# A change to a kernel

A Trainium2 kernel in raw Bass. Each change is traced through the code before it is run; then its result is given, and at the end why.

## The inputs

From the reference program:

~~~python
D_MODEL = 1024
BATCH = 1
SEQ = 256
DEPTH = 2
DEC_BATCH = 8
DEC_SEQ = 1
PAST_LEN = 2048
PAGE_SIZE = 128
D_CONV = D_MODEL
CONV_W = 3
N_HEADS = 4
D_MLSTM = 2 * D_MODEL
DV = D_MLSTM // N_HEADS
DK = DV // 2
D_QK = N_HEADS * DK
CHUNK = 64
D_FF = 2816
EPS = 1e-6
IN_SIZES = (D_CONV, D_CONV, D_CONV, D_QK, D_QK, D_MLSTM, D_MLSTM, N_HEADS, N_HEADS, D_MODEL, D_MODEL)
IN_COLS = 3 * D_CONV + 2 * D_QK + 2 * D_MLSTM + 2 * N_HEADS + 2 * D_MODEL
kernel_name = 'gated_conv_mlstm_macaron_step'
_drawn_inputs = setup_inputs
def setup_inputs(seed: int = 0) -> dict:
    key = jax.random.key(seed)
    ks = jax.random.split(key, 24)
    nrm = lambda k, shp, s: jax.random.normal(k, shp, jnp.float32) * s
    gain = lambda k, shp: 1.0 + 0.05 * jax.random.normal(k, shp, jnp.float32)
    return {
        'x_prompt': nrm(ks[0], (BATCH, SEQ, D_MODEL), 1.0),
        'x_sample': nrm(ks[1], (DEC_BATCH, DEC_SEQ, D_MODEL), 1.0),
        'state_conv': nrm(ks[2], (DEPTH, DEC_BATCH, CONV_W - 1, D_CONV), 1.0),
        'state_mlstm_c': nrm(ks[3], (DEPTH, DEC_BATCH, N_HEADS, DK, DV), 1.0),
        'state_mlstm_n': nrm(ks[4], (DEPTH, DEC_BATCH, N_HEADS, DK), 1.0),
        'state_mlstm_m': nrm(ks[5], (DEPTH, DEC_BATCH, N_HEADS), 1.0),
        'g_ffn1': gain(ks[6], (DEPTH, D_MODEL)),
        'w_ffn1_gu': nrm(ks[7], (DEPTH, D_MODEL, 2 * D_FF), D_MODEL ** -0.5),
        'w_ffn1_down': nrm(ks[8], (DEPTH, D_FF, D_MODEL), D_FF ** -0.5),
        'g_mix': gain(ks[9], (DEPTH, D_MODEL)),
        'w_in': nrm(ks[10], (DEPTH, D_MODEL, IN_COLS), D_MODEL ** -0.5),
        'w_conv': nrm(ks[11], (DEPTH, CONV_W, D_CONV), CONV_W ** -0.5),
        'b_igate': nrm(ks[12], (DEPTH, N_HEADS), 0.1),
        'b_fgate': jnp.linspace(3.0, 6.0, N_HEADS, dtype=jnp.float32) + nrm(ks[13], (DEPTH, N_HEADS), 0.1),
        'g_head': gain(ks[14], (DEPTH, D_MLSTM)),
        'w_proj_a': nrm(ks[15], (DEPTH, D_CONV, D_MODEL), D_CONV ** -0.5),
        'w_proj_b': nrm(ks[16], (DEPTH, D_MLSTM, D_MODEL), D_MLSTM ** -0.5),
        'w_out': nrm(ks[17], (DEPTH, D_MODEL, D_MODEL), D_MODEL ** -0.5),
        'g_ffn2': gain(ks[18], (DEPTH, D_MODEL)),
        'w_ffn2_gu': nrm(ks[19], (DEPTH, D_MODEL, 2 * D_FF), D_MODEL ** -0.5),
        'w_ffn2_down': nrm(ks[20], (DEPTH, D_FF, D_MODEL), D_FF ** -0.5),
        'g_final': gain(ks[21], (D_MODEL,)),
    }
def setup_inputs(seed=0):
    import zlib
    import numpy as np
    out = dict(_drawn_inputs(seed))
    spreads = {}
    factors = {'g_head': 2.923}
    for name, (base, spread) in spreads.items():
        noise = np.random.default_rng([zlib.crc32(name.encode()), seed]).standard_normal(out[name].shape)
        drawn = base * np.exp(spread * noise) if base else spread * noise
        out[name] = __import__('jax').numpy.asarray(drawn.astype(out[name].dtype))
    for name, factor in factors.items():
        out[name] = (out[name] * factor).astype(out[name].dtype)
    return out
~~~

## The kernel

This version passes the check below. Parts that the changes do not touch are left out, as marked.

~~~python
import concourse.bass as bass
from concourse import mybir
from contextlib import ExitStack
F32 = mybir.dt.float32
F32R = mybir.dt.float32r
ACT = mybir.ActivationFunctionType
ALU = mybir.AluOpType
P = 128
DEPTH = 2
D = 1024
NP, NS = 256, 8
T = NP + NS
H, DK, DV = 4, 256, 512
# ... lines 14 to 17 left out
VT_TILES = H * DV // P
VPH = DV // P
KPH = DK // P
GATE_COL = 3 * D + 2 * H * DK + 2 * H * DV
# ... lines 22 to 29 left out
FFN_CHUNKS = C_DOWN + DOWN_CHUNKS * DOWN_GROUPS
FFN_GROUPS = 2 * FFN_PAIRS + DOWN_GROUPS
UNIT_GROUPS = D // GW
C_IN = FFN_CHUNKS
C_PA = C_IN + 11 * UNIT_GROUPS * 2
# ... lines 35 to 38 left out
G_IN = FFN_GROUPS
G_PA = G_IN + 11 * UNIT_GROUPS
G_PB = G_PA + 4
G_WO = G_PB + 4
# ... lines 43 to 48 stand in the diff
SCRATCH = 2048
AHEAD = 3
U_GB, U_GC, U_XA, U_Q, U_K, U_V, U_O = 0, 1, 2, 3, 4, 5, 7
ORDER_G = {name: G_IN + UNIT_GROUPS * n for n, name in enumerate(["q", "k", "v0", "v1", "gc", "xa", "gb", "o0", "o1", "ga", "gm"])}
# ... lines 53 to 56 left out
def build_program(nc, x_prompt, x_sample, state_conv, state_c, state_n, state_m, g_ffn1, w_gu1, w_dn1,
                  g_mix, w_in, w_conv, b_i, b_f, g_head, w_pa, w_pb, w_out, g_ffn2, w_gu2, w_dn2, g_final,
                  y_prompt, y_sample, conv_p, c_p, n_p, m_p, conv_s, c_s, n_s, m_s):
    with ExitStack() as ctx:
        def sb(name, shape, dt=F32):
            return ctx.enter_context(nc.sbuf_tensor(name, shape, dt))
        def sem(name):
            return ctx.enter_context(nc.semaphore(name))
        X = sb("residual", [P, KT, T])
        A_h = sb("operand_hi", [P, KT, T], F32R)
        A_l = sb("operand_lo", [P, KT, T], F32R)
        wide = sb("wide_operand", [P, M_TILE + 2 * KT, T], F32R)
# ... lines 69 to 71 left out
        v_rows = wide[:, 2 * VT_TILES:2 * VT_TILES + 8, :].rearrange("p a t -> p (a t)")[:, 0:H * DV]
        QK = sb("q_k", [P, 2 * KT, T])
        GA, GM = QK[:, 0:KT, :], QK[:, KT:2 * KT, :]
        VH = sb("v_heads", [P, VT_TILES, T])
        k_tok = sb("k_tokens", [P, 2, H * DK])
        v_tok = sb("v_tokens", [P, 2, H * DV])
        U = sb("conv_input", [P, KT, T])
        C = [sb(f"c_state{i}", [P, KPH, DV]) for i in range(2)] + \
            [v_tok[:, i // 2, (i % 2) * KPH * DV:(i % 2 + 1) * KPH * DV].rearrange("p (a b) -> p a b", a=KPH) for i in range(4)]
# ... lines 81 to 83 left out
        act_tmp = sb("act_tmp", [P, 2, T])
        val = sb("value_tmp", [P, 2, T])
        val2 = sb("value_tmp2", [P, 2, T])
        sq = sb("squares", [P, 2, T])
        sq_sum = sb("square_sums", [P, 2, T])
        rstd = sb("rstd", [P, T])
        stage = sb("stage", [P, 2, DV])
        ident = sb("identity", [P, P])
        ones = sb("ones", [P, P])
# ... lines 93 to 104 left out
        n_old = sb("n_old", [NS * H, DK])
        small = sb("small_transposed", [P, SM_END])
        q_s = sb("q_samples", [P, H, KPH, NS])
        wk_s = sb("wk_samples", [P, H, KPH, NS])
        n_new = sb("n_new", [P, KPH, H, NS])
        qn = sb("q_times_n", [P, KPH, H, NS])
# ... lines 111 to 115 left out
        np_col = sb("n_prompt_columns", [P, H * KPH])
        head_den = sb("head_denominators", [P, 2, H])
        head_ms = sb("head_square_columns", [P, 2, H])
        head_f = sb("head_factors", [P, 2, H])
        ps = ctx.enter_context(nc.psum_tensor("psum", [P, 8, 512], F32))
        V_BANK, S_BANK, T_BANK = 4, 5, 6
# ... lines 122 to 128 stand in the diff
        gate_f = U[0:H, 0, :]
        gate_mn = U[0:H, 1, :]
        gate_na = U[0:H, 2, :]
# ... lines 132 to 136 left out
        gate_i = sq[0:H, 0, :]
        s_inter = sq[0:H, 1, 0:NS]
        conv_rows = VH[0:2 * NS, 0:4, :].rearrange("p a t -> p (a t)")[:, 0:D]
        aw = VH[0:H, 12:15, 0:NP]
        rstd_sq = sq_sum[:, 0:1, :]
        rstd_2 = rstd[:, :].rearrange("p (a t) -> p a t", a=1).broadcast_to([P, 2, T])
        aw_t = small[:, SM_AW:SM_S].rearrange("p (kind st h) -> p kind st h", kind=3, st=2)
        s_bc = small[:, SM_S:SM_N].rearrange("p (h kind b) -> p h kind b", h=H, kind=3)
        n_t = small[:, SM_N:SM_CV].rearrange("p (kt b h) -> p kt b h", kt=KPH, b=NS)
# ... lines 146 to 152 left out
        y_rms = ps[:, S_BANK, 0:3]
        y_scale = head_f[:, :, :].rearrange("p a h -> p (a h)")[:, 0:3]
        y_rows = VH[:, 0:12, :].rearrange("p a t -> p (a t)")[:, 0:3 * D].rearrange("p (s d) -> p s d", s=3)
        pair = [ps[:, 0:2, 0:T], ps[:, 2:4, 0:T]]
        num_s = ps[:, S_BANK, 0:P].rearrange("p (h v b) -> p h v b", h=H, v=VPH)
# ... lines 158 to 161 left out
        np_ps = ps[:, S_BANK, 176:176 + H * KPH]
        npt_ps = ps[0:H * KPH, S_BANK, 256:256 + P]
# ... lines 164 to 179 left out
        sums_ready = sem("sums_ready")
        norm_sum = sem("norm_sum")
# ... lines 182 to 221 left out
        tail_copied = sem("tail_copied")
        c_loaded = [sem(f"c_loaded{i}") for i in range(6)]
        c_stored = [sem(f"c_stored{i}") for i in range(6)]
# ... lines 225 to 230 stand in the diff
        hs_root = sem("sample_root")
        ya_hi = sem("convolution_operand_hi")
        b_ready = sem("gated_heads_ready")
# ... lines 234 to 240 left out
        n_stored = sem("n_stored")
        n_read = sem("n_stores_read")
# ... lines 243 to 248 left out
        def own_step(eng):
            eng.sem_inc(passed, 1)
        def par_loads(eng, l0, l1):
            for i in range(l0, l1):
# ... lines 253 to 257 left out
        def _(sp):
            def load(l, c, slot, dst, src):
                sp.wait_ge(split_lo, l * CHUNKS + c + 1)
                own_step(sp)
                sp.dma_start(dst, src).then_inc(w_loaded[slot], 16)
            def rows_of(w, l, k0, n, col):
                return w[bass.ds(l, 1), k0 * P:(k0 + n) * P, bass.ds(col, GW)].rearrange(
# ... lines 265 to 278 left out
            def unit(l, c0, col):
                for j in range(8):
                    load(l, c0 + j, j % SLOTS, to(j % SLOTS), rows_of(w_in, l, CK * (j % 2), CK, col + GW * (j // 2)))
# ... lines 282 to 306 left out
        def _(pool):
# ... lines 308 to 316 left out
            for s in (x_ready, chunk_done, *pair_free, *tr_free, *c_stored, *stage_stored, n_stored, m_stored, c_new, b_ready):
                pool.sem_inc(s, 1)
            with pool.Fori(0, DEPTH) as l:
                pool.wait_ge(chunk_done, 1 + l * CHUNKS)
                own_step(pool)
                pool.memset(wg_h.bitcast(F32), 0.0)
                pool.memset(wg_l.bitcast(F32), 0.0).then_inc(wg_zero, 1)
                pool.wait_ge(chunk_done, 1 + l * CHUNKS + C_IN)
                own_step(pool)
                pool.memset(v_rows[:, :].bitcast(F32), 0.0).then_inc(v_zero, 1)
                def load_c(n, s, stores, b, h):
                    pool.wait_ge(num_done, l * (NS * H) + (n + (1 if s < 2 else -1)))
                    pool.wait_ge(c_stored[s], 1 + l * (16 * PER_SLOT[s]) + stores * 16)
                    pool.dma_start(C[s][:, :, :], state_c[bass.ds(l, 1), b, bass.ds(h, 1)].rearrange(
                        "x y (kt p) v -> p (x y kt) v", p=P)).then_inc(c_loaded[s], 16)
# ... lines 332 to 334 left out
                own_step(pool)
# ... lines 336 to 348 left out
            return (T_BANK, T_BANK + 1, V_BANK, S_BANK)[t] if t < 4 else T_BANK + t % 2
        def token_dst(t):
            n, dst = (t - 4, k_tok) if t < 8 else (t - 8, v_tok)
# ... lines 352 to 357 stand in the diff
        def _(act):
            def ahead(l, c, j):
                act.wait_ge(chunk_done, 1 + l * CHUNKS + c)
# ... lines 361 to 371 left out
            def squares(l, q, ready=None):
# ... lines 373 to 376 left out
                if q >= 2:
                    act.wait_ge(sums_ready, l * (3 * NORMS) + (n // 4 * 3 + q - 1))
                dst = sq if q else sq_sum
                act.activation(dst[:, :, :], X[:, 2 * q:2 * q + 2, :], ACT.Square).then_inc(sq_ready, 1)
            def operand_his(l, q, off):
                for f in range(2):
                    k = 2 * q + f
                    ins = act.activation(A_h[:, k, :], X[:, k, :], ACT.Copy, scale=par[:, bass.ds(l * PARS + (off + k), 1)])
                ins.then_inc(operand_hi, 1)
            def norm_root_of(l, n):
                act.wait_ge(norm_sum, l * NORMS + (n + 1))
                act.activation(rstd[:, :], ps[:, 7, 0:T], ACT.Sqrt, bias=eps[:, 0:1], scale=1.0 / D).then_inc(norm_root, 1)
            def ffn(l, which, c0, g0, norm, off):
                def pair_of(i, first):
                    for j in range(4):
# ... lines 392 to 394 left out
                        if j == 2:
                            act.wait_ge(pair_free[0], 1 + l * (GROUPS // 2) + (i + (g0 // 2 + 1)))
                            act.activation(act_tmp[:, :, :], act_tmp[:, :, :], ACT.Silu).then_inc(gate_done, 1)
                    act.wait_ge(pair_free[1], 1 + l * (GROUPS // 2) + (i + (g0 // 2 + 1)))
                    act.activation(G_h[:, bass.ds(i * 2, 2), :], val[:, :, :], ACT.Copy).then_inc(hidden_hi, 1)
# ... lines 400 to 423 left out
            with act.Fori(0, DEPTH) as l:
                def l1(c=0):
                    return l + (1 + c)
# ... lines 427 to 434 left out
                act.dma_start(n_old[:, :], state_n[bass.ds(l, 1)].rearrange("a b h k -> (a b h) k")).then_inc(small_loaded, 16)
                act.dma_start(m_old[:, :], state_m[bass.ds(l, 1)].rearrange("a b h -> h (a b)"), allow_slow_non_contiguous=True).then_inc(small_loaded, 16)
                act.wait_ge(prep_tr, 4)
                act.dma_start(conv_rows, state_conv[bass.ds(l, 1)].rearrange("a b j d -> (a b j) d")).then_inc(small_loaded, 16)
                act.dma_start(wg[:, :, :], w_in[bass.ds(l, 1), :, GATE_COL:GATE_COL + 2 * H].rearrange(
                    "a (k p) n -> p (a k) n", p=P)).then_inc(small_loaded, 16)
                act.dma_start(conv_s[bass.ds(l, 1), :, 0, :], state_conv[bass.ds(l, 1), :, 1, :]).then_inc(small_loaded, 16)
                ffn(l, 0, 0, 0, 0, PAR_MIX)
                def unit(c0, evac, sample=lambda g, s: None, last=lambda g: None):
                    for g in range(4):
                        for j in range(2):
                            sample(g, j)
                            ahead(l, c0 + 2 * g + j, 2 * g + j)
                        if evac:
                            evac(g)
                        last(g)
                def gate_weights(g):
                    if g == 1:
                        act.wait_ge(wg_zero, l1())
# ... lines 454 to 458 left out
                def gate_part(g):
                    if g == 0:
                        act.wait_ge(gate_exp_in, l1())
                        act.activation(gate_ex, gate_na, ACT.Exp)
                        act.drain()
                        act.activation(gate_ln, gate_ex, ACT.Ln, bias=ones[0:H, 0:1]).then_inc(gate_log, 1)
                    if g == 2:
                        act.wait_ge(gate_rows, l1())
# ... lines 467 to 477 left out
                def scale_c(n, s, stores, b, h):
                    act.wait_ge(c_loaded[s], l * (16 * PER_SLOT[s]) + (stores * 16 + 16))
                    act.activation(C[s][:, :, :], C[s][:, :, :], ACT.Copy,
                                   scale=s_bc[:, bass.ds(h, 1), 0, b:b + 1].rearrange("p a c -> p (a c)")).then_inc(c_scaled, 1)
                def store_c(n, s, b, h):
                    act.wait_ge(c_new, 1 + l * (NS * H) + (n + 1))
                    act.dma_start(c_s[bass.ds(l, 1), b, bass.ds(h, 1)].rearrange("x y (kt p) v -> p (x y kt) v", p=P),
                                  C[s][:, :, :]).then_inc(c_stored[s], 16)
                def samples(i, n0):
                    h = i + (n0 - 12) // 4
                    def step(g, j):
                        if j == state_chunk(i, g, n0):
                            scale_c(i * 4 + (n0 + g), 2 + g, h, g, h)
                    return step, lambda g: store_c(i * 4 + (n0 + g), 2 + g, g, h)
# ... lines 492 to 494 left out
                def v_row_hi(t):
                    act.wait_ge(v_zero, l1())
# ... lines 497 to 502 left out
                def head_square(h):
# ... lines 504 to 508 left out
                    act.activation(VH[:, VPH * h:VPH * h + VPH, 0:NP], both, ACT.Copy).then_inc(av_read, 1)
                def prompt_state(h):
                    for s in range(KPH):
                        act.wait_ge(cp_done, l * (2 * H) + (2 * h + s + 1))
                        act.activation(stage[:, s, :], ps[:, T_BANK + s, :], ACT.Copy).then_inc(cp_copied, 1)
                    for s in range(KPH):
                        act.wait_ge(cp_copied, l * (2 * H) + (2 * h + s + 1))
                        act.dma_start(c_p[bass.ds(l, 1), 0, h, s * P:(s + 1) * P, :].rearrange("a p v -> p (a v)"),
                                      stage[:, s, :]).then_inc(stage_stored[s], 16)
                def l1_state(i, j):
                    for n in l1_states(i, j):
                        scale_c(n, n % 2, n // 2, 4 + n // H, n % H)
                def l1_last(i):
                    for j in range(2):
                        for n in l1_states(i, j):
                            store_c(n, n % 2, 4 + n // H, n % H)
                    if i == 0:
                        for t in range(4):
                            v_row_hi(t)
                    l1_state(i + 1, 0)
                    if 1 <= i < 4:
                        for t in range(4 * i, 4 * i + 4):
                            token_copy(t)
                    if i >= 5 and i % 2 == 1:
                        prompt_state((i - 5) // 2)
                    if i >= 3 and i % 2 == 1 and i < 11:
                        head_exps((i - 3) // 2)
# ... lines 536 to 547 stand in the diff
                act.dma_start(conv_p[bass.ds(l, 1), 0].rearrange("a r d -> (a r) d"),
# ... lines 549 to 556 stand in the diff
                for i in range(2):
                    unit(i * 8 + (C_IN + 56), lambda g: sigmoids(i, g, "o0", act_tmp[:, :, :]), *samples(i, 12))
                act.wait_ge(npt_copied, l1())
                act.dma_start(n_p[bass.ds(l, 1), 0].rearrange("a h (kt p) -> (a h kt) p", p=P), np_row).then_inc(n_stored, 16)
                with act.Fori(0, 2) as i:
                    unit(i * 8 + (C_IN + 72), lambda g: sigmoids(i, g, "ga", QK[:, bass.ds(i * 8 + 2 * g, 2), :]), *samples(i, 20))
                act.wait_ge(chunk_done, 1 + l * CHUNKS + C_PA)
                own_step(act)
                for q in range(4):
                    act.activation(A_h[:, 2 * q:2 * q + 2, :], U[:, 2 * q:2 * q + 2, :], ACT.Copy).then_inc(ya_hi, 1)
                for g in range(4):
# ... lines 568 to 574 left out
                    if g == 2:
                        act.wait_ge(hs_sum, l1())
                        act.activation(r_den[:, :, :], den_s, ACT.Sqrt, bias=eps[:, 0:1], scale=1.0 / DV).then_inc(hs_root, 1)
# ... lines 578 to 589 left out
            act.activation(y_scale[:, 0:2], y_rms[:, 0:2], ACT.Sqrt, bias=eps[:, 0:1], scale=1.0 / D)
            act.activation(y_scale[0:NS, 2:3], y_rms[0:NS, 2:3], ACT.Sqrt, bias=eps[0:NS, 0:1], scale=1.0 / D).then_inc(y_root, 1)
# ... lines 592 to 600 left out
            act.wait_ge(n_stored, 1 + DEPTH * 16 * (H + 1))
# ... lines 602 to 604 left out
        def _(dve):
            TT, STT, TS = dve.tensor_tensor, dve.scalar_tensor_tensor, dve.tensor_scalar
# ... lines 607 to 611 left out
            def add_squares(l, q):
                n = norm_n[0]
                norm_n[0] += 1
                dve.wait_ge(sq_ready, l * (4 * NORMS) + (n + 1))
# ... lines 616 to 622 stand in the diff
                    k = 2 * q + f
                    ins = STT(A_l[:, k, :], X[:, k, :], par_at(l, off + k), A_h[:, k, :].bitcast(F32), ALU.mult, ALU.subtract)
                ins.then_inc(operand_ready, 2)
# ... lines 626 to 629 left out
            def par_at(l, c):
                return par[:, bass.ds(l * PARS + c, 1)]
            def ffn(l, which, c0, g0, norm, off):
                def pair_of(i, first):
                    at = l * (2 * FFN_PAIRS) + (i + (which * FFN_PAIRS + 1))
                    for j in range(4):
                        if j == 2:
                            wait_group(l, i * 4 + (c0 + 2))
                            TT(act_tmp[:, :, :], pair[0], rstd_2, ALU.mult).then_inc(pair_free[0], 1)
# ... lines 639 to 643 left out
                    TT(val[:, :, :], act_tmp[:, :, :], pair[1], ALU.mult).then_inc(pair_free[1], 1)
                    dve.wait_ge(hidden_hi, at)
                    TT(G_l[:, bass.ds(i * 2, 2), :], val[:, :, :], G_h[:, bass.ds(i * 2, 2), :].bitcast(F32),
# ... lines 647 to 650 left out
                for g in range(DOWN_GROUPS):
# ... lines 652 to 656 left out
                    TT(val[:, :, :], pair[g % 2], rstd_2, ALU.mult).then_inc(pair_free[g % 2], 1)
                    dve.drain()
                    x = X[:, 2 * g:2 * g + 2, :]
                    STT(x, val[:, :, :], 0.5, x, ALU.mult, ALU.add).then_inc(x_ready, 1)
# ... lines 661 to 663 left out
            dve.memset(ones[:, :], 1.0).then_inc(split_lo, SLOTS)
            dve.wait_ge(const_ready, 1)
            TT(pick[:, :], ident[:, 0:NS], ident[:, 32:32 + NS], ALU.add).then_inc(prep_copied, 1)
# ... lines 667 to 680 left out
            with dve.Fori(0, DEPTH) as l:
                def l1(c=0):
                    return l + (1 + c)
# ... lines 684 to 690 left out
                def unit(c0, evac, sample=lambda g, s: None, last=lambda g: None):
                    for g in range(4):
                        for j in range(2):
                            sample(g, j)
                            ahead(l, c0 + 2 * g + j, 2 * g + j)
                        if evac:
                            wait_group(l, c0 + 2 * g + 2)
                            evac(g)
                        last(g)
# ... lines 700 to 703 left out
                def gate_part(g):
                    if g == -1:
                        dve.wait_ge(gates_done, l1())
# ... lines 707 to 714 left out
                        STT(gate_na, gate_mn, 2.0, gate_f, ALU.mult, ALU.subtract).then_inc(gate_exp_in, 1)
                    if g == 1:
                        dve.wait_ge(gate_log, l1())
# ... lines 718 to 723 left out
                    if g == 2:
                        dve.tensor_tensor_scan(gate_mx, aw[:, 0, :], aw[:, 0, :], 0.0, ALU.max, ALU.max)
                        TT(s_inter, gate_lf[:, NP:T], m_old[:, :], ALU.add)
                        dve.drain()
                        dve.wait_ge(m_stored, 1 + l * 32)
                        TS(rows[:, 0, :], gate_mx, -1.0, None, ALU.mult)
                        TT(rows[:, 1, :], gate_b, gate_mx, ALU.add)
                        TT(m_new[:, :], s_inter, gate_i[:, NP:T], ALU.max)
                        dve.drain()
                        TT(s_rows[:, 0, :], s_inter, m_new[:, :], ALU.subtract)
                        TT(s_rows[:, 1, :], gate_i[:, NP:T], m_new[:, :], ALU.subtract)
                        TS(s_rows[:, 2, :], m_new[:, :], -1.0, None, ALU.mult).then_inc(gate_rows, 1)
# ... lines 736 to 740 left out
                def gate_weights(g):
                    if g == 1:
                        dve.wait_ge(wg_hi, l1())
# ... lines 744 to 747 left out
                unit(C_IN, scaled(lambda g: QK[:, 2 * g:2 * g + 2, :]), norm_part, gate_weights)
                unit(C_IN + 8, scaled(lambda g: QK[:, 8 + 2 * g:10 + 2 * g, :]),
                     lambda g, j: gate_part(-1) if (g, j) == (0, 1) else None, gate_part)
                dve.wait_ge(small_done, l1())
# ... lines 752 to 755 left out
                TS(q_s[:, :, :, :].rearrange("p h k b -> p (h k) b"), QK[:, 0:KT, NP:T], DK ** -0.5, None, ALU.mult)
                for kt in range(KPH):
                    TT(wk_s[:, :, kt, :], QK[:, KT + kt:2 * KT:KPH, NP:T], s_bc[:, :, 1, :], ALU.mult)
                    TT(n_new[:, kt, :, :], n_t[:, kt, :, :].rearrange("p b h -> p h b"), s_bc[:, :, 0, :], ALU.mult)
                dve.drain()
                for kt in range(KPH):
                    TT(n_new[:, kt, :, :], n_new[:, kt, :, :], wk_s[:, :, kt, :], ALU.add)
                dve.drain()
                for kt in range(KPH):
                    TT(qn[:, kt, :, :], n_new[:, kt, :, :], q_s[:, :, kt, :], ALU.mult)
                dve.drain()
                TT(qn_sum[:, :, :], qn[:, 0, :, :], qn[:, 1, :, :], ALU.add).then_inc(qn_ready, 1)
                with dve.Fori(0, 2) as i:
                    unit(i * 8 + (C_IN + 16), scaled(lambda g: VH[:, bass.ds(i * 8 + 2 * g, 2), :]))
                def sample_state(n, s, b, h):
                    dve.wait_ge(c_scaled, l * (NS * H) + (n + 1))
                    dve.wait_ge(vbc_done, l * (NS * H) + (n + 1))
                    for kt in range(KPH):
# ... lines 774 to 786 stand in the diff
                    TT(v_rows[32:32 + NS, cols], ps[0:NS, token_bank(t), :], v_rows[0:NS, cols].bitcast(F32),
                       ALU.subtract).then_inc(tr_free[t % 2], 1)
                def head_decay(h):
                    dve.wait_ge(score_done, l * H + (h + 1))
                    STT(decay[:, 0:NP], ps[:, T_BANK + 1, 0:NP], aw_t[:, 0, 0, h:h + 1], causal[:, :], ALU.add, ALU.min)
                    STT(decay[:, NP:NP + P], ps[:, T_BANK + 1, P:NP], aw_t[:, 0, 1, h:h + 1], causal[:, 0:P],
                        ALU.add, ALU.min).then_inc(decay_arg, 1)
                    for st in range(2):
                        kk = k_tok[:, st, h * DK:(h + 1) * DK]
                        TS(kk, kk, aw_t[:, 1, st, h:h + 1], None, ALU.mult)
                def head_score(h):
                    dve.wait_ge(decay_ready, l * H + (h + 1))
                    STT(score, ps[:, T_BANK, 0:NP + P], DK ** -0.5, decay, ALU.mult, ALU.mult).then_inc(score_ready, 1)
                def head_factors():
# ... lines 801 to 804 left out
                    STT(head_den[:, :, :], den_c, -1.0, head_den[:, :, :], ALU.mult, ALU.max)
# ... lines 806 to 811 left out
                def head_diagonals():
                    dve.wait_ge(head_root, l1())
# ... lines 814 to 817 left out
                    for half in range(2):
                        for x in range(4):
                            ins = TS(diag[half][:, x, :], ident[:, :], head_f[:, x % 2, 2 * half + x // 2:2 * half + x // 2 + 1], None, ALU.mult)
                        ins.then_inc(diag_ready, 1)
                def sample_den():
                    dve.wait_ge(den_done, l1())
# ... lines 824 to 826 left out
                    STT(r_den[:, :, :], d, -1.0, r_den[:, :, :], ALU.mult, ALU.max)
                    dve.drain()
                    dve.reciprocal(r_den[:, :, :], r_den[:, :, :])
                    dve.wait_ge(n_stored, 1 + l * (16 * (H + 1)))
                    dve.tensor_copy(n_out, n_rows_ps).then_inc(n_out_ready, 1)
                def l1_last(i):
                    if i == 0:
                        for t in range(4):
                            v_row_lo(t)
                        sample_den()
                    if i >= 3 and i % 2 == 1 and i < 11:
                        head_decay((i - 3) // 2)
                def xa_evac(g):
                    TT(U[:, 2 * g:2 * g + 2, :], U[:, 2 * g:2 * g + 2, :], pair[g % 2], ALU.mult).then_inc(pair_free[g % 2], 1)
                    dve.drain()
                    dve.tensor_copy(u_keep[:, 2 * g:2 * g + 2, :], U[:, 2 * g:2 * g + 2, NP - 2:T])
                def gb_evac(g):
                    for f in range(2):
                        k = 2 * g + f
                        w = [par_at(l, PAR_CONV + KT * j + k) for j in range(3)]
                        TS(val[:, f, :], U[:, k, :], w[2], None, ALU.mult)
                    for j in (1, 0):
                        dve.drain()
                        for f in range(2):
                            k = 2 * g + f
                            w = par_at(l, PAR_CONV + KT * j + k)
                            t = val[:, f, 2 - j:NP]
                            STT(t, U[:, k, 0:NP - 2 + j], w, t, ALU.mult, ALU.add)
                            t = val[:, f, NP:T]
                            STT(t, cv_t[:, k, :, j], w, t, ALU.mult, ALU.add)
                    dve.drain()
                    TT(val[:, :, :], val[:, :, :], rstd_2, ALU.mult)
                    dve.drain()
                    TT(U[:, 2 * g:2 * g + 2, :], val[:, :, :], pair[g % 2], ALU.mult).then_inc(pair_free[g % 2], 1)
                    dve.drain()
                def gc_evac(g):
# ... lines 863 to 868 stand in the diff
                dve.tensor_copy(np_col[:, :], np_ps)
                head_factors()
                dve.wait_ge(tail_done, l1())
                for s in range(2):
# ... lines 873 to 879 stand in the diff
                        heads = VH[:, tile:tile + 2, 0:NP]
                        if tile == 0:
                            dve.wait_ge(npt_done, l1())
# ... lines 883 to 885 left out
                        TT(act_tmp[:, :, :], pair[g % 2], rstd_2, ALU.mult).then_inc(pair_free[g % 2], 1)
                        dve.wait_ge(sig_done, l * 16 + (i * 4 + (g + 1)))
                        for f in range(2):
                            w = par[:, bass.ds(l * PARS + (i * 8 + (PAR_HEAD + 2 * g + f)), 1)]
                            STT(val[:, f, 0:NP], act_tmp[:, f, 0:NP], w,
                                VH[:, bass.ds(tile + f, 1), 0:NP].rearrange("p a t -> p (a t)"), ALU.mult, ALU.mult)
                            TS(gate_s[:, bass.ds(tile + f, 1), :].rearrange("p a b -> p (a b)"), act_tmp[:, f, NP:T], w, None, ALU.mult)
                        dve.drain()
                        dve.tensor_copy(B_h[:, bass.ds(tile, 2), 0:NP], val[:, :, 0:NP])
                        dve.drain()
                        TT(B_l[:, bass.ds(tile, 2), 0:NP], val[:, :, 0:NP], B_h[:, bass.ds(tile, 2), 0:NP].bitcast(F32),
                           ALU.subtract).then_inc(b_ready, 1)
                    unit(i * 8 + (C_IN + 56), o_evac, samples(i, 12))
                with dve.Fori(0, 2) as i:
                    unit(i * 8 + (C_IN + 72), scaled(lambda g: QK[:, bass.ds(i * 8 + 2 * g, 2), :]), samples(i, 20))
# ... lines 901 to 904 left out
                def sample_heads():
                    dve.wait_ge(num_done, l * (NS * H) + (NS * H + 2))
                    for v in range(VPH):
                        TT(h_s[:, :, v, :], num_s[:, :, v, :], r_den[:, :, :], ALU.mult)
# ... lines 909 to 911 left out
                    for v in range(1, VPH - 1):
                        TT(h_sum[:, :, :], h_sq[:, :, v, :], h_sq[:, :, 0, :] if v == 1 else h_sum[:, :, :], ALU.add)
                        dve.drain()
                    TT(h_sum[:, :, :], h_sum[:, :, :], h_sq[:, :, VPH - 1, :], ALU.add).then_inc(hs_sum_ready, 1)
                def sample_gated():
                    dve.wait_ge(hs_root, l1())
                    dve.reciprocal(h_sum[:, :, :], r_den[:, :, :])
                    dve.drain()
                    for v in range(VPH):
# ... lines 921 to 925 left out
                    dve.tensor_copy(B_h[:, :, NP:T], hs_f)
                    dve.drain()
                    TT(B_l[:, :, NP:T], hs_f, B_h[:, :, NP:T].bitcast(F32), ALU.subtract).then_inc(b_ready, 1)
                dve.wait_ge(sig_done, l * 16 + 16)
                own_step(dve)
# ... lines 931 to 941 left out
                def mix(g, idx):
                    TT(val[:, :, :], GM[:, idx, :], pair[g % 2], ALU.mult).then_inc(pair_free[g % 2], 1)
                    dve.drain()
                    TT(val[:, :, :], val[:, :, :], GA[:, idx, :], ALU.add)
                    dve.drain()
                    dve.tensor_copy(M_h[:, idx, :], val[:, :, :])
                    dve.drain()
                    TT(M_l[:, idx, :], val[:, :, :], M_h[:, idx, :].bitcast(F32), ALU.subtract).then_inc(operand_ready, 2)
# ... lines 950 to 954 left out
                for g in range(4):
# ... lines 956 to 958 left out
                    TT(X[:, 2 * g:2 * g + 2, :], X[:, 2 * g:2 * g + 2, :], pair[g % 2], ALU.add).then_inc(pair_free[g % 2], 1)
# ... lines 960 to 969 left out
            for s in range(3):
                n = P if s < 2 else NS
                dve.wait_ge(y_tr, s + 1)
                for half in range(2):
                    cols = slice(half * 512, (half + 1) * 512)
                    STT(y_rows[0:n, s, cols], ps[0:n, y_banks[s] + half, :], y_scale[0:n, s:s + 1], g_rows[0:n, cols],
                        ALU.mult, ALU.mult).then_inc(y_copied, 1)
        @block.tensor
        def _(pe):
            def product(l, c, slot, n, out, src_h, src_l, k0, first, last, then=None):
# ... lines 980 to 982 left out
                for f in range(2):
                    cols = slice(f * P, (f + 1) * P)
                    for k in range(n):
                        a, z = first and k == 0, last and k == n - 1
# ... lines 987 to 990 left out
            def group_free(l, g2, p):
                pe.wait_ge(pair_free[p], 1 + l * (GROUPS // 2) + g2)
            def operand(l, n):
# ... lines 994 to 1002 stand in the diff
                        group_free(l, i + g0 // 2, g)
                        for j in range(2):
                            if first:
# ... lines 1006 to 1034 left out
            pe.transpose(ps[0:KT, 4, 0:KT], gf_rows[:, 0:KT], ident[0:KT, 0:KT]).then_inc(num_done, 2)
            with pe.Fori(0, DEPTH) as l:
                def l1(c=0):
                    return l + (1 + c)
                ffn(l, 0, 0, 0, OP_NORM1, 0)
                def unit(c0, g0, before=lambda g, s: None, after=lambda g, s: None, end=lambda g: None):
                    for g in range(4):
                        for j in range(2):
                            before(g, j)
                            if j == 0:
                                group_free(l, g0 + g // 2, g % 2)
                            product(l, c0 + 2 * g + j, (2 * g + j) % SLOTS, CK, pair[g % 2], A_h, A_l, CK * j, j == 0, j == 1)
                            after(g, j)
                        end(g)
                unit(C_IN, G_IN // 2, lambda g, j: operand(l, OP_NORM2 + CK * (j + 1)) if g == 0 else None,
                     lambda g, j: norm_sums(l, 1) if (g, j) == (0, 0) else None)
                pe.wait_ge(wg_ready, l1())
                for k in range(KT):
                    cols = slice(36 * k, 36 * k + P)
                    o = ps[:, T_BANK, 0:T]
# ... lines 1055 to 1059 left out
                pe.wait_ge(gate_exps, l1())
# ... lines 1061 to 1079 left out
                def tokens(t):
                    if t < 4:
                        pe.wait_ge(small_copied, l1())
                    else:
                        pe.wait_ge(tr_free[t % 2], 1 + l * 8 + t // 2)
                    for x in range(4):
                        if t < 4:
                            src = VH[:, t * 4 + x, NP:T]
# ... lines 1088 to 1094 left out
                def scores(h):
# ... lines 1096 to 1100 left out
                    for st in range(2):
                        for kt in range(KPH):
                            pe.matmul(ps[:, T_BANK, st * NP:st * NP + NP - st * P],
                                      QK[:, KT + h * KPH + kt, st * P:(st + 1) * P],
                                      QK[:, h * KPH + kt, st * P:NP], start=kt == 0, stop=kt == KPH - 1)
                    pe.matmul(ps[:, T_BANK + 1, 0:NP], ident[0:H, h:h + 1].broadcast_to([H, P]),
                              rows[:, 0, :], start=True, stop=True).then_inc(score_done, 1)
                def values(h):
                    pe.wait_ge(score_ready, l * H + (h + 1))
                    for v in range(VPH):
                        out = ps[:, T_BANK + v // 2, (v % 2) * NP:(v % 2 + 1) * NP]
                        for st in range(2):
                            w = v_tok[:, st, h * DV + v * P:h * DV + (v + 1) * P]
# ... lines 1114 to 1116 left out
                    for tt in range(2):
                        for st in range(tt + 1):
                            at = st * NP + (tt - st) * P
                            pe.matmul(den_c[:, tt, h:h + 1], score[:, at:at + P], ones[:, 0:1], start=st == 0, stop=st == tt)
                def head_columns(h):
                    pe.wait_ge(av_read, l * H + (h + 1))
                    for tt in range(2):
                        for v in range(VPH):
                            at = (v % 2) * NP + tt * P
                            ins = pe.matmul(ms_c[:, tt, h:h + 1], stage[:, v // 2, at:at + P], ones[:, 0:1],
                                            start=v == 0, stop=v == VPH - 1)
                    ins.then_inc(columns_done, 1)
                def prompt_state(h):
                    for n in range(KPH * h, KPH * h + KPH):
                        for st in range(2):
                            ins = pe.matmul(np_ps[:, n:n + 1], k_tok[:, st, n * P:(n + 1) * P], ones[:, 0:1], start=st == 0, stop=st == 1)
                    ins.then_inc(np_done, 1)
                    for n in range(KPH * h, KPH * h + KPH):
                        for st in range(2):
                            ins = pe.matmul(ps[:, T_BANK + n % 2, :], k_tok[:, st, n * P:(n + 1) * P],
                                            v_tok[:, st, h * DV:(h + 1) * DV], start=st == 0, stop=st == 1)
                        ins.then_inc(cp_done, 1)
                def broadcast_v(n, b, h):
# ... lines 1140 to 1147 stand in the diff
                            q = q_s[:, bass.ds(h, 1), kt, b:b + 1].rearrange("p a c -> p (a c)")
                            ins = pe.matmul(out, C[s][:, kt, v * P:(v + 1) * P], q, start=kt == 0, stop=kt == KPH - 1)
                    ins.then_inc(num_done, 1)
                def sample_den():
                    pe.wait_ge(qn_ready, l1())
                    pe.matmul(den_s, ones[:, :], qn_sum[:, :, :], start=True, stop=True)
                    for kt in range(KPH):
                        ins = pe.transpose(n_rows_ps[:, kt * P:(kt + 1) * P], n_new[:, kt, :, :].rearrange("p h b -> p (h b)"), ident[:, :])
                    ins.then_inc(den_done, 1)
# ... lines 1157 to 1163 stand in the diff
                            pe.wait_ge(tr_free[p], 1 + l * 8 + 2)
                        sample_den()
                    for n in l1_states(i, j):
                        broadcast_v(n, 4 + n // H, n % H)
                def l1_after(i, j):
# ... lines 1169 to 1175 stand in the diff
                        head_columns((i - 5) // 2)
                        prompt_state((i - 5) // 2)
                def l1_end(i):
# ... lines 1179 to 1188 left out
                unit(C_IN + 32, ORDER_G["gc"] // 2, l1_before, l1_after, l1_end)
                unit(C_IN + 40, ORDER_G["xa"] // 2, lambda g, j: l1_before(4 + g, j), lambda g, j: l1_after(4 + g, j),
                     lambda g: l1_end(4 + g))
                unit(C_IN + 48, ORDER_G["gb"] // 2, lambda g, j: l1_before(8 + g, j), lambda g, j: l1_after(8 + g, j),
# ... lines 1193 to 1197 left out
                def factors():
                    pe.wait_ge(columns_read, l1())
                    pe.transpose(npt_ps, np_col[:, :], ident[:, :]).then_inc(npt_done, 1)
                    pe.wait_ge(tail_copied, l1())
                    for half in range(2):
                        pe.wait_ge(diag_ready, l * 2 + (half + 1))
                        for x in range(4):
                            ins = pe.matmul(ps[:, T_BANK + half, x * P:(x + 1) * P], ones[:, :], diag[half][:, x, :], start=True, stop=True)
                        ins.then_inc(factors_done, 1)
                for i in range(2):
                    unit(i * 8 + (C_IN + 56), i * 2 + ORDER_G["o0"] // 2, *samples(i, 12),
                         lambda g: (numerator(12, 2, 0, 0), factors()) if (i, g) == (0, 0) else None)
                with pe.Fori(0, 2) as i:
                    unit(i * 8 + (C_IN + 72), i * 2 + ORDER_G["ga"] // 2, *samples(i, 20))
                for g in range(4):
                    group_free(l, (G_PA + g) // 2, g % 2)
                    for j in range(2):
# ... lines 1215 to 1219 left out
                        if h < H:
                            numerator(28 + h, h, NS - 1, h)
                    if g == 2:
                        pe.wait_ge(hs_sum_ready, l1())
                        own_step(pe)
                        pe.matmul(den_s, ones[:, :], h_sum[:, :, :], start=True, stop=True).then_inc(hs_sum, 1)
                pe.wait_ge(b_ready, 1 + l * 9 + 9)
                own_step(pe)
# ... lines 1228 to 1245 left out
            pe.wait_ge(x_ready, 1 + DEPTH * 8 - 1)
            for s in range(2):
                y_transposes(s, range(KT - 2))
# ... lines 1249 to 1256 stand in the diff
INPUTS = ["x_prompt", "x_sample", "state_conv", "state_mlstm_c", "state_mlstm_n", "state_mlstm_m",
          "g_ffn1", "w_ffn1_gu", "w_ffn1_down", "g_mix", "w_in", "w_conv", "b_igate", "b_fgate", "g_head",
          "w_proj_a", "w_proj_b", "w_out", "g_ffn2", "w_ffn2_gu", "w_ffn2_down", "g_final"]
OUTPUTS = [(1, NP, D), (NS, 1, D), (DEPTH, 1, 2, D), (DEPTH, 1, H, DK, DV), (DEPTH, 1, H, DK), (DEPTH, 1, H),
           (DEPTH, NS, 2, D), (DEPTH, NS, H, DK, DV), (DEPTH, NS, H, DK), (DEPTH, NS, H)]
# ... lines 1262 to 1276 left out
~~~

## The check

Each version is built for the chip and then run in the instruction-level simulator with its race detector on. The run must end, and the outputs must be finite and agree with the reference within bounds. A version can fail by a data race, a semaphore race, a deadlock, NaN or inf, wrong values, a read of memory that it has not written, or a refusal by the build. The simulator fills memory that was never written with NaN and refuses most reads of bytes that still belong to an earlier tile. The race detector takes semaphore waits and drains, with what follows from them, as order. Queue order serves between TensorE's matmuls and transposes, except in the row-tile case below; on another engine it does not order a compute instruction's write after an earlier compute instruction's read, whatever the distance. It also counts as data races, when nothing orders them, two engines on one PSUM bank and 32-partition quadrant, reads included; two matmuls from different row tiles of one tiling mode into one bank and quadrant; and two Pool instructions in which different Q7 cores both read or both write the same 16 partitions, the cores being counted from each operand's start partition. A wait on an engine's compute instruction covers its earlier compute instructions. Most reads of SBUF or PSUM bytes last written under another tensor's name are refused, padding included.

## Change 1, to the kernel above

~~~diff
--- before.py
+++ after.py
@@ -43,6 +43,7 @@
 G_FFN2 = G_WO + 4
 GROUPS = G_FFN2 + FFN_GROUPS
 assert CHUNKS % SLOTS == 0 and C_IN % SLOTS == 0 and GROUPS % 2 == 0 and G_IN % 2 == 0
+SUMMED = [*range(0, 7), *range(20, 28)]
 M_TILE = 2 * VT_TILES
 WG_TILE = 2 * FT
 assert M_TILE + 2 * KT >= WG_TILE + 4
@@ -122,7 +123,8 @@
         decay = sq[:, :, :].rearrange("p a t -> p (a t)")[:, 0:NP + P]
         score = val2[:, :, :].rearrange("p a t -> p (a t)")[:, 0:NP + P]
         diag = [t[:, :, :].rearrange("p a t -> p (a t)")[:, 0:4 * P].rearrange("p (s t) -> p s t", s=4) for t in (sq_sum, sq)]
-        n_out = act_tmp[0:NS * H, 0, 0:DK]
+        n_out = val[0:NS * H, 0, 0:DK]
+        q_c = act_tmp[:, :, :].rearrange("p a t -> p (a t)")[:, 0:DV]
         np_row = val2[0:H * KPH, 1, T - P:T]
         h_s = val2[:, 0, 0:P].rearrange("p (h v b) -> p h v b", h=H, v=VPH)
         h_sq = val2[:, 1, 0:P].rearrange("p (h v b) -> p h v b", h=H, v=VPH)
@@ -225,6 +227,7 @@
         vbc_done = sem("value_broadcast")
         c_scaled = sem("c_scaled")
         c_new = sem("c_new")
+        q_c_ready = sem("q_times_c_ready")
         num_done = sem("sample_num_done")
         hs_sum_ready = sem("sample_sum_ready")
         hs_sum = sem("sample_sum_done")
@@ -352,6 +355,8 @@
             return dst[:, n % 2, (n // 2) * 512:(n // 2 + 1) * 512]
         def l1_states(i, j):
             return (i - 1 + j,) if i == 11 or (1 <= i < 11 and j == 0) else ()
+        def summed(n):
+            return SUMMED.index(n) + 1 if n in SUMMED else 0
         def state_chunk(i, g, n0):
             return 1 if n0 == 12 and i == 0 and g == 0 else 0
         @block.scalar
@@ -536,12 +541,14 @@
                     if i >= 4 and i % 2 == 0:
                         head_square((i - 4) // 2)
                 unit(C_IN + 32, None, last=l1_last)
-                unit(C_IN + 40, None, last=lambda g: l1_last(4 + g))
-                unit(C_IN + 48, None, lambda g, j: l1_state(8 + g, 1) if j else None, lambda g: l1_last(8 + g))
                 act.wait_ge(n_out_ready, l1())
                 for h in range(H):
                     act.dma_start(n_s[bass.ds(l, 1), :, h, :].rearrange("a b k -> (a b) k"),
                                   n_out[h * NS:(h + 1) * NS, :]).then_inc(n_stored, 16)
+                unit(C_IN + 40, None, last=lambda g: l1_last(4 + g))
+                act.wait_ge(n_stored, 1 + l * (16 * (H + 1)) + 16 * H)
+                act.sem_inc(n_read, 1)
+                unit(C_IN + 48, None, lambda g, j: l1_state(8 + g, 1) if j else None, lambda g: l1_last(8 + g))
                 act.wait_ge(columns_read, l1())
                 act.activation(head_ms[:, :, :], head_ms[:, :, :], ACT.Sqrt, bias=eps[:, 0:1], scale=1.0 / DV).then_inc(head_root, 1)
                 act.wait_ge(tail_copied, l1())
@@ -549,8 +556,6 @@
                               stage[0:2, :, :].rearrange("p a b -> p (a b)")).then_inc(stage_stored[0], 16)
                 act.dma_start(conv_s[bass.ds(l, 1), :, 1, :].rearrange("a b d -> (a b) d"),
                               stage[2:2 + NS, :, :].rearrange("p a b -> p (a b)")).then_inc(stage_stored[1], 16)
-                act.wait_ge(n_stored, 1 + l * (16 * (H + 1)) + 16 * H)
-                act.sem_inc(n_read, 1)
                 def sigmoids(i, g, name, t):
                     act.wait_ge(pair_free[g % 2], 1 + l * (GROUPS // 2) + (i * 2 + (ORDER_G[name] // 2 + g // 2 + 1)))
                     act.activation(t, t, ACT.Sigmoid).then_inc(sig_done, 1)
@@ -616,7 +621,11 @@
                 if q:
                     if q > 1:
                         dve.wait_ge(sums_ready, l * (3 * NORMS) + (n // 4 * 3 + q - 1))
-                    TT(sq_sum[:, :, :], sq_sum[:, :, :], sq[:, :, :], ALU.add).then_inc(sums_ready, 1)
+                    ins = TT(sq_sum[:, :, :], sq_sum[:, :, :], sq[:, :, :], ALU.add)
+                    if q == 3:
+                        dve.drain()
+                        ins = TT(sq_sum[:, 0, :], sq_sum[:, 0, :], sq_sum[:, 1, :], ALU.add)
+                    ins.then_inc(sums_ready, 1)
             def operand_los(l, q, off):
                 dve.wait_ge(operand_hi, l * (4 * NORMS) + norm_n[0])
                 for f in range(2):
@@ -774,13 +783,30 @@
                         w = wk_s[:, bass.ds(h, 1), kt, b:b + 1].rearrange("p a c -> p (a c)")
                         ins = STT(C[s][:, kt, :], ps[:, V_BANK, :], w, C[s][:, kt, :], ALU.mult, ALU.add)
                     ins.then_inc(c_new, 1)
+                def state_sum(n, s, b, h):
+                    dve.wait_ge(num_done, l * (NS * H) + (n + 2))
+                    q = [q_s[:, bass.ds(h, 1), kt, b:b + 1].rearrange("p a c -> p (a c)") for kt in range(KPH)]
+                    TS(q_c, C[s][:, 0, :], q[0], None, ALU.mult)
+                    dve.drain()
+                    STT(q_c, C[s][:, 1, :], q[1], q_c, ALU.mult, ALU.add).then_inc(q_c_ready, 1)
                 def samples(i, n0):
+                    if summed(n0):
+                        def step(g, j):
+                            n = (i * 4 + (n0 + g), 2 + g, g, i + (n0 - 12) // 4)
+                            if j == 0:
+                                sample_state(*n)
+                            else:
+                                state_sum(*n)
+                        return step
                     return lambda g, j: sample_state(i * 4 + (n0 + g), 2 + g, g, i + (n0 - 12) // 4) if j == state_chunk(i, g, n0) else None
                 def l1_state(i, j):
                     for n in l1_states(i, j):
                         sample_state(n, n % 2, 4 + n // H, n % H)
                     if i >= 4 and i % 2 == 0 and j == 0:
                         head_score((i - 4) // 2)
+                    for n in l1_states(i, 0) if j else ():
+                        if summed(n):
+                            state_sum(n, n % 2, 4 + n // H, n % H)
                 def v_row_lo(t):
                     dve.wait_ge(v_hi, l * 4 + (t + 1))
                     cols = slice(t * 512, (t + 1) * 512)
@@ -863,6 +889,8 @@
                     TT(U[:, 2 * g:2 * g + 2, :], pair[g % 2], rstd_sq.broadcast_to([P, 2, T]), ALU.mult).then_inc(pair_free[g % 2], 1)
                 unit(C_IN + 32, gc_evac, l1_state, l1_last)
                 unit(C_IN + 40, xa_evac, lambda g, j: l1_state(4 + g, j), lambda g: l1_last(4 + g))
+                dve.wait_ge(n_read, l1())
+                own_step(dve)
                 unit(C_IN + 48, gb_evac, lambda g, j: l1_state(8 + g, j), lambda g: l1_last(8 + g))
                 dve.wait_ge(np_done, l * H + H)
                 dve.wait_ge(num_done, l * (NS * H) + (12 + 2))
@@ -873,7 +901,6 @@
                     dve.wait_ge(stage_stored[s], 1 + l * (16 * STAGE_STORES) + 16 * H)
                 dve.tensor_copy(stage[0:2 + NS, :, :], ps[0:2 + NS, T_BANK:T_BANK + 2, :]).then_inc(tail_copied, 1)
                 head_diagonals()
-                dve.wait_ge(n_read, l1())
                 for i in range(2):
                     def o_evac(g):
                         tile = i * 8 + 2 * g
@@ -994,9 +1021,7 @@
                 pe.wait_ge(operand_ready, l * OPS + n)
             def norm_sums(l, n):
                 pe.wait_ge(sums_ready, l * (3 * NORMS) + 3 * (n + 1))
-                for f in range(2):
-                    ins = pe.matmul(ps[:, 7, 0:T], ones[:, :], sq_sum[:, f, :], start=f == 0, stop=f == 1)
-                ins.then_inc(norm_sum, 1)
+                pe.matmul(ps[:, 7, 0:T], ones[:, :], sq_sum[:, 0, :], start=True, stop=True).then_inc(norm_sum, 1)
             def ffn(l, which, c0, g0, op, norm):
                 def pair_of(i, first):
                     for g in range(2):
@@ -1140,8 +1165,15 @@
                     pe.wait_ge(c_new, 1 + l * (NS * H) + n)
                     pe.matmul(ps[:, V_BANK, :], pick[:, b:b + 1].broadcast_to([P, P]),
                               v_rows[:, bass.ds(h * DV, DV)], start=True, stop=True).then_inc(vbc_done, 1)
-                def numerator(n, s, b, h):
+                def numerator(n, s, b, h, place=None):
                     pe.wait_ge(c_new, 1 + l * (NS * H) + (n + 1))
+                    if place is not None:
+                        pe.wait_ge(q_c_ready, l * len(SUMMED) + place)
+                        for v in range(VPH):
+                            out = num_s[:, bass.ds(h, 1), v, b:b + 1].rearrange("p a c -> p (a c)")
+                            ins = pe.matmul(out, q_c[:, v * P:(v + 1) * P], ones[:, 0:1], start=True, stop=True)
+                        ins.then_inc(num_done, 1)
+                        return
                     for v in range(VPH):
                         for kt in range(KPH):
                             out = num_s[:, bass.ds(h, 1), v, b:b + 1].rearrange("p a c -> p (a c)")
@@ -1157,7 +1189,7 @@
                 def samples(i, n0):
                     h = i + (n0 - 12) // 4
                     return (lambda g, j: None if j else broadcast_v(i * 4 + (n0 + g), g, h),
-                            lambda g, j: numerator(i * 4 + (n0 + g), 2 + g, g, h) if j and not state_chunk(i, g, n0) else None)
+                            lambda g, j: numerator(i * 4 + (n0 + g), 2 + g, g, h, i * 4 + summed(n0 + g) if summed(n0) else None) if j and not state_chunk(i, g, n0) else None)
                 def l1_before(i, j):
                     if (i, j) == (1, 0):
                         for p in range(2):
@@ -1169,7 +1201,7 @@
                     if (i, j) == (1, 1):
                         pe.wait_ge(n_out_ready, l1())
                     for n in l1_states(i, 0) if j else ():
-                        numerator(n, n % 2, 4 + n // H, n % H)
+                        numerator(n, n % 2, 4 + n // H, n % H, summed(n) or None)
                     for n in l1_states(i, 1) if j else ():
                         numerator(n, n % 2, 4 + n // H, n % H)
                     if i >= 5 and i % 2 == 1 and j == 0:
@@ -1249,8 +1281,7 @@
             pe.wait_ge(sums_ready, DEPTH * (3 * NORMS) + 3)
             for s in range(3):
                 n = P if s < 2 else NS
-                for f in range(2):
-                    ins = pe.matmul(y_rms[0:n, s:s + 1], sq_sum[:, f, s * P:s * P + n], ones[:, 0:1], start=f == 0, stop=f == 1)
+                ins = pe.matmul(y_rms[0:n, s:s + 1], sq_sum[:, 0, s * P:s * P + n], ones[:, 0:1], start=True, stop=True)
             ins.then_inc(y_sums, 1)
             for s in range(3):
                 y_transposes(s, range(KT - 2, KT) if s < 2 else range(KT)).then_inc(y_tr, 1)
~~~

### Trace

**Step 1, the hunks in order.**
- `SUMMED` = 0..6 and 20..27, 15 entries.
- `n_out` moves from `act_tmp` to `val`. `q_c` is the first 512 of the 528 fp32 of `act_tmp`.
- New semaphore `q_c_ready`; helper `summed(n)`, 1-based place or 0.
- ACT: the `n_s` stores move to after the gc unit. The `n_stored` wait and `n_read` increment move to between the xa and gb units.
- DVE `add_squares`: at q == 3, a drain and a fold of `sq_sum[:, 1]` into `sq_sum[:, 0]`.
- DVE `state_sum`: reads `C[s]` and `q_s`, writes `q_c`. It is called at j == 1 in the ga/gm units and in `l1_state`.
- DVE `n_read` wait moves to before the gb unit.
- PE `norm_sums`: one matmul over `sq_sum[:, 0]`.
- PE `numerator`: optional `place`, 4 matmuls on `q_c` with a ones column, bank 5.
- PE `samples` and `l1_after` pass `place`; `y_rms` uses one matmul per s.

**Step 2, the fold of the squares.** Does the second add see the first? `dve.drain()` stands between them. The increment sits on the fold for q == 3 and on the plain add for q = 1 and 2. That is three per norm, matching `3 * (n + 1)` in `norm_sums`. PE reads `sq_sum[:, 0, :]` after that wait. `rstd_sq` shares row 0; its writing lines are left out, but its value depends on the root, which waits `norm_sum`. `start=True, stop=True` on one matmul replaces a sum of two partials. `y_rms` waits `DEPTH * (3 * NORMS) + 3` and takes row 0 in the same way. The values agree.

**Step 3, the arithmetic of `q_c`.** Per partition k, `q_c[k, d] = C[k,0,d]*q0[k] + C[k,1,d]*q1[k]`, with a drain between the TS and the STT. The matmul has stationary `q_c[:, v*P:(v+1)*P]` (128 by 128) and moving `ones[:, 0:1]`. It yields the sum over k for 128 values of d, in column (h, v, b). The old code summed over kt and k, so the value is the same. Operands are fp32 SBUF, output fp32 PSUM, one column. By the Trainium skill's PSUM page a start clears bits over the bank, not data; each numerator now stands alone, so no partial sum is lost.

**Step 4, counts of `q_c_ready`.** Layer 0: n = 0 waits 1, n = 6 waits 7. For the ga unit with i = 0, g = 0, `summed(20)` = 8. For i = 1, g = 0, the wait is 4 + 8 = 12, and 24 sits at index 11, so it agrees. For i = 1, g = 3, 4 + 11 = 15. Layer 1, n = 0 waits 16. DVE increments once per `state_sum`: 7 in the first part (i = 1..7), 8 in the later units. For n0 = 12, `summed(12)` is 0 and the old branches remain; n = 7..11 give `summed(n) or None` = None.

**Step 5, reuse of `q_c`.** Can `state_sum(n)` overwrite what PE still reads? It waits `num_done` at 32l + n + 2. The initial transpose adds 2, so n numerators are finished, 0 to n-1. The preceding numerator has read `q_c`, and it had itself waited for the preceding STT. For n = 20, `q_c` was last used at 6, and `act_tmp` since then by `o_evac`. Its last `TS(gate_s..., act_tmp...)` is followed by `dve.drain()`. The sigmoid on `act_tmp` is covered by `sig_done`. The first `o_evac` write of `act_tmp` comes after `dve.wait_ge(num_done, l * (NS * H) + (12 + 2))`, which covers numerator 6. The second FFN's writes follow `sample_heads`, which waits 34. These uses are ordered.

**Step 6, reload of `C[s]`.** `state_sum` is a new reader. `load_c` for s < 2 waits n + 1, so numerators up to n-2, the slot's last holder. That numerator waited `q_c_ready`, so the DVE read is over. For s >= 2 it waits n - 1, numerators up to n-4; slot period 4. For n = 30 in slot 2, wait 29 covers up to 26, and the last holder is 24. The chain closes.

**Step 7, does `state_sum(n)` see `sample_state(n)`'s write of `C[s]`?** Both run on DVE. `num_done` at n + 2 reaches only numerator n-1, which waited c_new n, so this wait does not cover state n. Between the two calls lies `ahead(...)` of j == 0; DVE's `ahead` is left out. It must leave a lo half behind `split_lo`, so at least one DVE operation appears to stand between. The Trainium skill's Vector engine page says that a semaphore, or one intervening DVE op, removed the stale read it measured. The check names waits and drains as order, and denies queue order explicitly for a write after a read. Printed lines show no conflicting access with nothing between. This remains a risk, not a shown fault.

**Step 8, `n_out` in `val`.** The writer is `sample_den` at group 0 of gc, after its drain and the `n_stored` wait at 1 + 80l. Does anything write `val` before the stores have read it? `gc_evac` and `xa_evac` touch U only. `gb_evac` writes `val[:, f, :]` first, behind `dve.wait_ge(n_read, l1())`. ACT raises `n_read` after `n_stored` reaches 1 + 80l + 64, four stores of 16. The fifth, `n_p`, is issued later on ACT, so it cannot help meet that wait. FFN readers of `val` on ACT were met through `hidden_hi`.

**Step 9, cycles.** At (i, 1) PE wants `state_sum(i-1)`. DVE wants numerator i-2, issued by PE at (i-1, 1). For n = 0 the count 32l + 2 already stands. At `n_read`, ACT must finish xa: `l1_last(7)` wants c_new 7 (DVE at (7,0)), `decay_arg` (DVE `l1_last(7)`), `cp_done` (PE at (7,0)) and the load of state 7, which wants numerators 0..5. All lie before DVE's new wait. `n_out_ready` comes from DVE group 0, so ACT after gc is served. In ga, numerator 19 lies in the preceding unit, before `state_sum(20)`. No cycle appears.

**Step 10, bank 5.** DVE's reads there after the gb unit follow `np_done` and `num_done` at 14. The next writer is numerator 12, which waits c_new 13. DVE makes that in `sample_state(12)`, after `head_diagonals`. The new branch adds no writer inside that window.

**Step 11, weighing.** Counts, reuse, reloads and the moved stores close. The riskiest new access is the DVE read of `C[s]` in step 7, whose only separation is the work of the unprinted `ahead`; if the detector wanted a drain there, it would be a data race. The riskiest moved access, `val`, is closed by the `n_read` wait. The forecast is a pass.

Verdict before the run: it passes the check (chance of passing: 71 in 100).

### Result

The version failed with a data race.

~~~text
RaceCondition: Single-core race (core 0)
READ(c_state0) without proper synchronization with prior op WRITE(c_state0) which is DVE instruction #236, but this READ is only synchronized with DVE instructions through #233.
Prior Instruction I-4409 : DVE TensorScalarPtr wait:S[value_broadcast]>=R[DVE_tmp_4204] out=[dt.float32@c_state0_set:[[1024, 128], [1, 512]]] in=[dt.float32@psum_set+2048:[[4096, 128], [1, 512]], dt.float32@wk_samples_set+4:[[64, 128], [1, 1]], dt.float32@c_state0_set:[[1024, 128], [1, 512]]] op0=AluOpType.mult reverse0=False op1=AluOpType.add reverse1=False apply_transpose=False is_tensor_scalar_addr=False is_scalar_tensor_tensor=True is_tensor_tensor_scan=False negate_second_output=False 
Current Instruction I-4418 : DVE TensorScalarPtr wait:S[sample_num_done]>=R[DVE_tmp_4415] out=[dt.float32@act_tmp_set:[[528, 128], [1, 512]]] in=[dt.float32@c_state0_set:[[1024, 128], [1, 512]], dt.float32@q_samples_set+4:[[64, 128], [1, 1]]] op0=AluOpType.mult reverse0=False op1=AluOpType.bypass reverse1=False apply_transpose=False is_tensor_scalar_addr=False is_scalar_tensor_tensor=False is_tensor_tensor_scan=False negate_second_output=False 
~~~

## Trying a fix

Step 7 raised this: in I-4418, `state_sum(0)`'s `TS` reads `c_state0`, written by I-4409, `sample_state(0)`'s kt = 0 STT, #236; the read is ordered only through #233. A drain opening `state_sum` supplies the order at both call sites, covering both kt writes.

~~~diff
--- before.py
+++ after.py
@@ -785,4 +785,5 @@
                     ins.then_inc(c_new, 1)
                 def state_sum(n, s, b, h):
+                    dve.drain()
                     dve.wait_ge(num_done, l * (NS * H) + (n + 2))
                     q = [q_s[:, bass.ds(h, 1), kt, b:b + 1].rearrange("p a c -> p (a c)") for kt in range(KPH)]
~~~

The drain finishes both STT writes of `C[s]` before `TS` and the following STT read them, for states 0 to 6 and 20 to 27. It raises no semaphore and waits on no other engine, so no count shifts and no cycle arises. The remaining risk is a fault that this first race hid, such as in the reuse of `act_tmp` or `val` against left-out lines; the printed waits appear to cover both. Chance of passing: 88 in 100.

The patched version passed the check.

The pass bears out that one missing order was the fault: both calls of `state_sum` now start behind a drain, and no second fault showed in the check, though the version was not run on a chip. It cures the fault and keeps the whole change. The drain also waits for Vector work other than the two state writes.

## Why change 1 failed

The rule comes from the check: a read after a write needs a wait or a drain, or what follows from them, even on one engine, TensorE's queue order aside. Before the change the printed readers of the updated state were PE's numerator and ACT's `store_c`, each behind its `c_new` wait at n + 1.

Chip harm is unclear: the kt 1 `STT` lies between the kt 0 write and `TS`, and the Trainium skill's Vector engine page reports that one intervening operation removed the stale reads it measured, without guaranteeing it.

The trace in hindsight. Step 7 found the read and the write and worked out that `num_done` does not cover state n. It then let the fault go: "so at least one DVE operation appears to stand between", and "Printed lines show no conflicting access with nothing between". It leaned on a guess about the unprinted `ahead` and missed the intervening operation that is printed, the kt 1 `STT`. Its closing "a risk, not a shown fault" led to the wrong forecast in step 11, and step 11 is also wrong that the work of `ahead` is the only separation. Neither is order for the check, and the page's remark is a chip measurement, not the detector's rule.

The printed code pointed to it: `state_sum` has a drain between `TS` and `STT` but none before `TS`, and `sample_state` ends with `ins.then_inc(c_new, 1)`, which no printed DVE line waits for. The left-out `ahead` could have held a wait or a drain that covers the write; the message, with its order only through #233, shows that nothing there did. The counts in steps 4, 6 and 9 hold on recount. Step 8 has a slip that does not bear on the result: `xa_evac` does not touch U only, since it also writes `u_keep`.

To carry over. When a change adds a read of a buffer that the same engine wrote earlier, TensorE aside, find the wait or drain that covers that very write, and compute which producer the nearby semaphore value actually reaches. An instruction in between is not order for this check.
